# A change to a kernel

A Trainium2 kernel in Tile. Each change is traced through the code before it is run; then its result is given, and at the end why.

## The inputs

From the reference program:

~~~python
D_MODEL = 1024
BATCH = 1
SEQ = 1024
DEPTH = 2
DEC_BATCH = 8
DEC_SEQ = 1
PAST_LEN = 8192
PAGE_SIZE = 128
H_RET = 4
RET_DK = 128
RET_DV = 128
RET_W = H_RET * RET_DV
RET_CHUNK = 128
GM_GROUPS = 4
GM_CH = 128
GM_W = GM_GROUPS * GM_CH
GMLP_CHUNK = 128
MIX_W = RET_W + GM_W
IN_W = 4 * RET_W + 2 * GM_W
D_FF = 2048
CONV_W = 3
ROPE_BASE = 10000.0
EPS = 1e-6
kernel_name = "hybrid_retention_gmlp_convffn_step"
_drawn_inputs = setup_inputs
def setup_inputs(seed: int = 0) -> dict:
    key = jax.random.key(seed)
    ks = jax.random.split(key, 24)
    def nrm(k, shape, s):
        return jax.random.normal(k, shape, jnp.float32) * s
    D = D_MODEL
    return {
        "x_prompt": nrm(ks[0], (BATCH, SEQ, D), 1.0),
        "x_sample": nrm(ks[1], (DEC_BATCH, DEC_SEQ, D), 1.0),
        "state_ret": nrm(ks[2], (DEPTH, DEC_BATCH, H_RET, RET_DK, RET_DV), 0.5),
        "state_conv": nrm(ks[3], (DEPTH, DEC_BATCH, CONV_W - 1, 2 * D_FF), 1.0),
        "c_prompt": nrm(ks[4], (BATCH, D), 1.0),
        "c_sample": nrm(ks[5], (DEC_BATCH, D), 1.0),
        "w_ada": nrm(ks[6], (DEPTH, D, 6 * D), D ** -0.5),
        "b_ada": nrm(ks[7], (DEPTH, 6 * D), 0.01),
        "g_mix": 1.0 + nrm(ks[8], (DEPTH, D), 0.01),
        "w_in": nrm(ks[9], (DEPTH, D, IN_W), D ** -0.5),
        "ret_gn_gain": 1.0 + nrm(ks[10], (DEPTH, RET_W), 0.01),
        "gmlp_ln_gain": 1.0 + nrm(ks[11], (DEPTH, GM_W), 0.01),
        "w_s": nrm(ks[12], (DEPTH, GM_GROUPS, GMLP_CHUNK, GMLP_CHUNK), GMLP_CHUNK ** -0.5),
        "b_s": 1.0 + nrm(ks[13], (DEPTH, GM_GROUPS, GMLP_CHUNK), 0.1),
        "w_out": nrm(ks[14], (DEPTH, MIX_W, D), MIX_W ** -0.5),
        "g_ffn": 1.0 + nrm(ks[15], (DEPTH, D), 0.01),
        "w_up": nrm(ks[16], (DEPTH, D, 2 * D_FF), D ** -0.5),
        "conv_w": nrm(ks[17], (DEPTH, CONV_W, 2 * D_FF), CONV_W ** -0.5),
        "conv_b": nrm(ks[18], (DEPTH, 2 * D_FF), 0.01),
        "w_down": nrm(ks[19], (DEPTH, D_FF, D), D_FF ** -0.5),
        "g_final": 1.0 + nrm(ks[20], (D,), 0.01),
    }
def setup_inputs(seed=0):
    import zlib
    import numpy as np
    out = dict(_drawn_inputs(seed))
    spreads = {}
    factors = {'g_mix': 5.33,
     'ret_gn_gain': 8.0,
     'gmlp_ln_gain': 5.633,
     'g_ffn': 5.493,
     'conv_b': 7.856,
     'g_final': 5.91}
    for name, (base, spread) in spreads.items():
        noise = np.random.default_rng([zlib.crc32(name.encode()), seed]).standard_normal(out[name].shape)
        drawn = base * np.exp(spread * noise) if base else spread * noise
        out[name] = __import__('jax').numpy.asarray(drawn.astype(out[name].dtype))
    for name, factor in factors.items():
        out[name] = (out[name] * factor).astype(out[name].dtype)
    return out
~~~

## The kernel

This version passes the check below. Parts that the changes do not touch are left out, as marked.

~~~python
from contextlib import ExitStack
import concourse.bass as bass
import concourse.tile as tile
from concourse import mybir
from concourse._compat import with_exitstack
F32 = mybir.dt.float32
F32R = mybir.dt.float32r
I32 = mybir.dt.int32
ACTF = mybir.ActivationFunctionType
ALU = mybir.AluOpType
AX = mybir.AxisListType
DEPTH = 2
D = 1024
SEQ = 1024
NB = 8
T = SEQ + NB
CW = 344
NC3 = 3
KT = 8
DFF = 2048
EPS = 1e-6
PAST = 8192
SLOT = T + 2
NSLOT = 23
QW = CW // 4
RS = 64.0 / 9.0
GAMMA = [1.0 - 2.0 ** (-5.0 - h) for h in range(4)]
P_GMIX, P_GFFN, P_GN, P_LN, P_CW, P_CB, P_ADA, P_W00, P_B0, NPAR = 0, 8, 16, 20, 24, 120, 152, 200, 204, 208
OUT_GROUPS = ((0, 1, 4), (5, 2), (3, 6, 7))
DOWN_GROUPS = ((0, 1), (2, 3), (4, 5), (6, 7), (8, 9, 10), (11, 12), (13, 14, 15))
DOWN_AFTER = {2: 0, 4: 1, 6: 2, 8: 3, 11: 4, 15: 5}
GROUPS3 = ((0, 1, 2), (3, 4, 5), (6, 7))
ORDER = (2, 0, 1)
RAW = 2
BUDGET = 2
ADA = (1, 0, 2, 3, 4, 5)
KB = 1.31
class Task:
    def __init__(self, gen, after, prio):
        self.gen, self.after, self.prio = gen, after, prio
        self.ready, self.done = 0, False
class Side:
    def __init__(self):
        self.q, self.now = [], 0
    def add(self, gen, after=(), prio=1):
        t = Task(gen, tuple(after), prio)
        i = 0
        while i < len(self.q) and self.q[i].prio <= prio:
            i += 1
        self.q.insert(i, t)
        return t
# ... lines 52 to 64 left out
    def drain(self, *tasks):
        while not all(t.done for t in tasks):
            self.tick(0.5)
# ... lines 68 to 73 left out
):
    nc = tc.nc
    cp = ctx.enter_context(tc.tile_pool(name="const", bufs=1))
    lp = ctx.enter_context(tc.tile_pool(name="layer", bufs=1))
    tp = ctx.enter_context(tc.tile_pool(name="slots", bufs=NSLOT))
    sp = ctx.enter_context(tc.tile_pool(name="small", bufs=2))
    pb = ctx.enter_context(tc.tile_pool(name="pbank", bufs=8, space=bass.MemoryType.PSUM))
    dp = ctx.enter_context(tc.tile_pool(name="dram", bufs=2, space=bass.MemoryType.DRAM))
    side = Side()
    count = [0]
    def slot(name, dt=F32):
        count[0] += 1
        return tp.tile([128, SLOT], dt, tag="t", name=f"{name}_{count[0]}")
    def bank(name):
        count[0] += 1
        return pb.tile([128, 512], F32, tag="bank", name=f"{name}_{count[0]}")
    def big():
        return bank("big")
    def sps():
        return bank("side")
    def small(shape, name, bufs=2):
        count[0] += 1
        return sp.tile(shape, F32, tag=name, name=f"{name}_{count[0]}", bufs=bufs)
    def v3(t, off=0):
        return t[:, off:off + T].rearrange("p (c n) -> p c n", c=NC3)
    ident = cp.tile([128, 128], F32, name="ident")
    ones_m = cp.tile([128, 32], F32, name="ones_m")
    qms = [cp.tile([128, 8, 32], F32, name=f"qm{i}") for i in range(1)]
    tri = cp.tile([128, 128], F32, name="tri")
    dec = cp.tile([128, 16], F32, name="dec")
    pars = cp.tile([128, DEPTH, NPAR], F32, name="pars")
    gf = cp.tile([128, 8], F32, name="gf")
    X = cp.tile([128, KT, T], F32, name="X")
    XS = cp.tile([128, KT, NB], F32, name="XS")
    ACS = cp.tile([128, KT, NB], F32, name="ACS")
    Hh = cp.tile([128, KT, T + 2], F32R, name="Hh")
    Hl = cp.tile([128, KT, T + 2], F32R, name="Hl")
    Hhf = Hh.bitcast(F32)
    vrows = cp.tile([128, DEPTH, 4, NB], F32, name="vrows")
    craw = slot("craw")[:, 0:256].rearrange("p (k b) -> p k b", k=KT)
    scond = cp.tile([128, KT, 32], F32, name="scond")
    pieces, units = [], []
    for l in range(DEPTH):
        def add(*aps):
            pieces.extend(aps)
            units.append(len(aps))
        def head(h):
            return [w_in[l, m] for m in (8 + h, 4 + h, h, 12 + h)]
        def group(g):
            return [w_in[l, 20 + g], w_in[l, 16 + g]]
        def rows(w, groups):
            o = 0
            for g in groups:
                yield [w[l, o + i] for i in range(len(g))]
                o += len(g)
# ... lines 129 to 147 left out
    def split(t, n):
        hi, lo = slot("hi", F32R), slot("lo", F32R)
        nc.scalar.activation(out=hi[:, 0:n], in_=t[:, 0:n], func=ACTF.Copy)
        nc.vector.tensor_tensor(out=lo[:, 0:n], in0=t[:, 0:n], in1=hi.bitcast(F32)[:, 0:n], op=ALU.subtract)
        return hi, lo
    class Weights:
        def __init__(self):
            self.raw, self.split = {}, {}
            self.issued = self.started = self.done = self.n = self.unit = 0
        def issue(self, upto):
            while self.issued < min(upto, len(pieces)):
                t = slot("raw")
                nc.sync.dma_start(out=t[:, 0:1024], in_=pieces[self.issued])
                self.raw[self.issued] = t
                self.issued += 1
        def high(self):
            i = self.started
            self.issue(i + 1)
            hi = slot("hi", F32R)
            nc.scalar.activation(out=hi[:, 0:1024], in_=self.raw[i][:, 0:1024], func=ACTF.Copy)
            self.split[i] = [hi]
            self.started += 1
            self.issue(self.started + RAW)
        def low(self):
            i = self.done
            lo = slot("lo", F32R)
            nc.vector.tensor_tensor(
                out=lo[:, 0:1024], in0=self.raw.pop(i)[:, 0:1024], in1=self.split[i][0].bitcast(F32)[:, 0:1024],
                op=ALU.subtract)
            self.split[i].append(lo)
            self.done += 1
        def prepare(self):
            if self.started == self.done:
                self.high()
            self.low()
        def ahead(self):
            if self.done < self.started:
                self.low()
            if self.unit < len(units) and self.started < min(self.n + units[self.unit], len(pieces)):
                self.high()
        def get(self, lazy=0):
            k = units[self.unit]
            while self.done < self.n + k - lazy:
                self.prepare()
            r = range(self.n, self.n + k)
            self.n += k
            self.unit += 1
            return r
        def __getitem__(self, i):
            while self.done <= i:
                self.prepare()
            return self.split[i]
        def tile(self, unit, t):
            hi, lo = self[unit[t // 8]]
            c = (t % 8) * 128
            return hi[:, c:c + 128], lo[:, c:c + 128]
    W = Weights()
    def mm3(out, whi, wlo, rhi, rlo, start, stop):
        nc.tensor.matmul(out, whi, rhi, start=start, stop=False)
        nc.tensor.matmul(out, whi, rlo, start=False, stop=False)
        nc.tensor.matmul(out, wlo, rhi, start=False, stop=stop)
    def chunk(c, last=0):
        n = CW + (last if c == NC3 - 1 else 0)
        return n, slice(c * CW, c * CW + n)
    def cols(c):
        return slice(c * CW, (c + 1) * CW)
    def unit(evac, R):
        u = W.get()
        a, b = None, small([128, 1], "wb", 4)
        for c in range(NC3):
            n, s = chunk(c, 2)
            ps = big()
            for k in range(KT):
                hi, lo = W.tile(u, k)
# ... lines 222 to 234 left out
    def joint(evacs, norms, order, ready, R):
        u = W.get()
        ab = [(slot("row"), small([128, 1], "wb", 4)) for _ in evacs]
        for o, c in enumerate(order):
            n, s = chunk(c, 2)
            for i, (a, b) in enumerate(ab):
                ready(c, i)
                ps = big()
                for k in range(KT):
                    hi, lo = W.tile(u, i * 8 + k)
# ... lines 245 to 255 left out
    def partial(acts, gt, first):
        u = W.get(lazy=1)
        K = len(acts)
        for m in range(KT):
            i = 0
            for c in range(NC3):
                ps = big()
                for k, (ah, al) in enumerate(acts):
                    hi, lo = W.tile(u, m * K + k)
# ... lines 265 to 280 left out
    def rsqrt(x, y, t):
        tt, stt = nc.vector.tensor_tensor, nc.vector.scalar_tensor_tensor
        nc.vector.tensor_scalar(
            out=y.bitcast(I32), in0=x.bitcast(I32), scalar1=-0.5, scalar2=float(0x5F1FFFF9),
            op0=ALU.mult, op1=ALU.add)
        tt(out=t, in0=y, in1=y, op=ALU.mult)
        stt(out=t, in0=t, scalar=-0.703952253, in1=x, op0=ALU.mult, op1=ALU.mult)
        stt(out=y, in0=t, scalar=0.703952253 * 2.38924456, in1=y, op0=ALU.add, op1=ALU.mult)
        tt(out=t, in0=y, in1=y, op=ALU.mult)
        tt(out=t, in0=t, in1=x, op=ALU.mult)
        stt(out=t, in0=t, scalar=-10.0 / 3.0, in1=t, op0=ALU.add, op1=ALU.mult)
        stt(out=y, in0=t, scalar=5.0, in1=y, op0=ALU.add, op1=ALU.mult)
    def squares(c, ms, hold, add=True, t=None):
        n = CW if c < 2 else CW - NB
        t = v3(slot("sq")) if t is None else t
        o, x = t[:, 0:len(ms), 0:n], X[:, ms[0]:ms[-1] + 1, c * CW:c * CW + n]
        nc.scalar.activation(out=o, in_=x, func=ACTF.Square)
        hold.append(t)
        if add and len(hold) == 2:
            a, b = hold
            nc.vector.tensor_tensor(out=a[:, :, 0:n], in0=a[:, :, 0:n], in1=b[:, :, 0:n], op=ALU.add)
    def add_squares(c, hold, gate=None):
        n = CW if c < 2 else CW - NB
        a, _, d = hold
        tt = nc.vector.tensor_tensor
        tt(out=a[:, 0:2, 0:n], in0=a[:, 0:2, 0:n], in1=d[:, 0:2, 0:n], op=ALU.add)
        if c == 2:
            if gate is not None:
                g = small([128, KT, NB], "gs")
                tt(out=g, in0=ACS, in1=gate[:, :, 1:9], op=ALU.mult)
                tt(out=XS, in0=XS, in1=g, op=ALU.add)
            q = small([128, KT, NB], "gs")
            nc.scalar.activation(out=q, in_=XS, func=ACTF.Square)
            for j, ms in enumerate(((0, 1, 2), (3, 4, 5), (6, 7))):
                nc.vector.tensor_reduce(
                    out=a[:, j, n:CW], in_=q[:, ms[0]:ms[-1] + 1].rearrange("p m b -> p b m"), axis=AX.X, op=ALU.add)
        return [a[:, 0], a[:, 1], a[:, 2]]
    def inv_rms(rows):
        return root(sums(rows))
    def sums(rows):
        ps = sps()
        for i, a in enumerate(rows):
            for j in range(4):
                nc.tensor.matmul(
                    ps[32 * j:32 * j + 32, 0:QW], ones_m, a[:, j * QW:(j + 1) * QW], start=(i == 0),
                    stop=(i == len(rows) - 1), tile_position=(0, 32 * j))
        return ps
    def root(ps):
        w = small([128, 3, QW], "rw", 1)
        nc.vector.tensor_scalar(
            out=w[:, 0], in0=ps[:, 0:QW], scalar1=EPS * RS, scalar2=None, op0=ALU.add)
        rsqrt(w[:, 0], w[:, 1], w[:, 2])
        return w[:, 1]
    def spread(w, js=range(4)):
        r = sps()
        for j in js:
            nc.tensor.matmul(
                r[:, j * QW:(j + 1) * QW], ident[:, 32 * j:32 * j + 1].to_broadcast([128, 128]), w,
                start=True, stop=True)
        return r
    def to_dram(w):
        rd = dp.tile([4, QW], F32, tag="rd", name=f"rd{count[0]}")
        nc.gpsimd.dma_start(out=rd, in_=w[0:128:32])
        return rd
    def from_dram(o, rd):
        nc.sync.dma_start(out=o, in_=rd.rearrange("j n -> (j n)")[0:o.shape[1]].partition_broadcast(128))
    def columns(B):
        b, t = B[:, :, 0:1].to_broadcast([128, KT, 2]), slice(T, T + 2)
        nc.scalar.activation(out=Hh[:, :, t], in_=b, func=ACTF.Copy)
        nc.vector.tensor_tensor(out=Hl[:, :, t], in0=b, in1=Hhf[:, :, t], op=ALU.subtract)
    def scaled(c, ms, A, late):
        n = CW if c < 2 else CW - NB
        s = slice(c * CW, c * CW + n)
        for m in ms:
            a, x = A[:, m, 0:1], X[:, m, s]
            nc.scalar.activation(out=Hh[:, m, s], in_=x, func=ACTF.Copy, scale=a)
            late.append(lambda x=x, a=a, m=m: nc.vector.scalar_tensor_tensor(
                out=Hl[:, m, s], in0=x, scalar=a, in1=Hhf[:, m, s], op0=ALU.mult, op1=ALU.subtract))
# ... lines 359 to 399 left out
        for ms in GROUPS3:
# ... lines 401 to 421 left out
    def rows_scale():
        R = slot("R")
        nc.gpsimd.memset(R[:, SEQ:T], 1.0)
        return R
    def final_partial(acts, gt, A, B=None, out=None):
        u = W.get(lazy=1)
        K = len(acts)
        norms = []
        R = None
        if out is None:
            R = rows_scale()
            columns(B)
        for o, c in enumerate(ORDER):
# ... lines 435 to 437 left out
            for ms in GROUPS3:
# ... lines 439 to 442 left out
                for i, (m, k) in enumerate(mk):
                    hi, lo = W.tile(u, m * K + k)
# ... lines 445 to 458 left out
                if out is None:
                    scaled(c, ms, A, late)
                squares(c, ms, hold, out is None or o < 2)
                if o == 0 and ms[0] == 0:
                    W[u[-1]]
# ... lines 464 to 478 left out
    class Ada:
        def __init__(self, l, mod):
            self.l, self.mod, self.raw, self.i = l, mod, {}, 0
        def issue(self, upto):
            while self.i < min(upto, 48):
                t = slot("ada")
                nc.sync.dma_start(out=t[:, 0:1024], in_=w_ada[self.l, ADA[self.i // 8], self.i % 8])
                self.raw[self.i] = t
                self.i += 1
        def part(self, p, ahead, by=2):
            mod = self.mod
            first = ADA.index(p) * 8
            self.issue(first + by)
            yield 2 if ahead else 9
            ps = sps()
            for k0 in range(0, KT, by):
                if ahead:
                    self.issue(first + min(k0 + by + ahead, KT))
                for k in range(k0, k0 + by):
                    w = self.raw.pop(first + k)
                    for j in range(4):
                        nc.tensor.matmul(
                            ps[32 * j:32 * j + 32, 0:256], scond[:, k, :], w[:, j * 256:(j + 1) * 256],
                            start=(k == 0), stop=(k == KT - 1), tile_position=(0, 32 * j))
                if not ahead:
                    self.issue(first + min(k0 + 2 * by, KT))
                yield 3 if ahead or k0 + by == KT else 9
            t = small([128, 256], "adat", 1)
            nc.scalar.activation(out=t, in_=ps[:, 0:256], func=ACTF.Copy)
            yield 4.5
            ps = sps()
            for n in range(2):
                nc.tensor.transpose(ps[:, n * 128:(n + 1) * 128], t[:, n * 128:(n + 1) * 128], ident)
            src = ps[:, 0:256].rearrange("p (n j b) -> p j n b", n=2, j=4)[:, :, :, 0:9]
            bias = pars[:, self.l, P_ADA + p * 8:P_ADA + (p + 1) * 8].rearrange("p (j n) -> p j n", n=2)
            nc.vector.tensor_tensor(
                out=mod[p].rearrange("p (j n) b -> p j n b", n=2), in0=src,
                in1=bias.unsqueeze(3).to_broadcast([128, 4, 2, 9]), op=ALU.add)
            if p in (0, 3):
                sh = mod[p]
                nc.vector.tensor_tensor(
                    out=sh[:, :, 1:9], in0=sh[:, :, 1:9], in1=sh[:, :, 0:1].to_broadcast([128, 8, 8]),
                    op=ALU.subtract)
            if p in (1, 4):
                g0 = P_GMIX if p == 1 else P_GFFN
                gb = pars[:, self.l, g0:g0 + 8].unsqueeze(2).to_broadcast([128, 8, 9])
                nc.vector.scalar_tensor_tensor(
                    out=mod[p], in0=mod[p], scalar=1.0, in1=gb, op0=ALU.add, op1=ALU.mult)
    mod = cp.tile([128, 7, 8, 9], F32, name="mod")
    mods = [[mod[:, p if p < 5 else 5 + l] for p in range(6)] for l in range(DEPTH)]
    adas = [Ada(l, mods[l]) for l in range(DEPTH)]
    def col(l, c):
        return pars[:, l, c:c + 1]
    def halves(src, evac):
        pss = [sps(), sps()]
        for q in range(8):
            nc.tensor.transpose(
                pss[q // 4][:, q % 4 * 128:(q % 4 + 1) * 128], src[:, q * 128:(q + 1) * 128], ident)
        for hf, ps in enumerate(pss):
            evac(hf, ps)
# ... lines 539 to 560 left out
    class Head:
        def __init__(self, l, h, R, cos, sin):
            self.l, self.h, self.R, self.cos, self.sin = l, h, R, cos, sin
            self.tasks = []
        def rope_evac(self, ps, name):
            q, b = ps
            sw = slot(name + "s")
            nc.scalar.activation(out=q[:, 0:T], in_=q[:, 0:T], func=ACTF.Identity, bias=b)
            nc.scalar.activation(out=sw[0:64, 0:T], in_=q[64:128, 0:T], func=ACTF.Copy)
            nc.scalar.activation(out=sw[64:128, 0:T], in_=q[0:64, 0:T], func=ACTF.Copy)
            self.sw = sw
            return q
        def rope(self, q, sw):
            nc.vector.tensor_tensor(out=q[:, 0:T], in0=q[:, 0:T], in1=self.cos[:, 0:T], op=ALU.mult)
            nc.vector.tensor_tensor(out=sw[:, 0:T], in0=sw[:, 0:T], in1=self.sin[:, 0:T], op=ALU.mult)
            nc.vector.tensor_tensor(out=q[:, 0:T], in0=q[:, 0:T], in1=sw[:, 0:T], op=ALU.add)
        def evac_v(self, ps):
            self.v, b = ps
            nc.scalar.activation(out=self.v[:, 0:T], in_=self.v[:, 0:T], func=ACTF.Identity, bias=b)
            self.tasks.append(side.add(self.task_v()))
        def evac_k(self, ps):
            self.k = self.rope_evac(ps, "k")
            self.tasks.append(side.add(self.task_k(self.sw), after=self.tasks))
        def evac_q(self, ps):
            self.q = self.rope_evac(ps, "q")
            self.tasks.append(side.add(self.task_q(self.sw), after=self.tasks))
        def evac_g(self, ps):
            self.g, b = ps
            nc.scalar.activation(out=self.g[:, 0:T], in_=self.g[:, 0:T], func=ACTF.Silu, bias=b)
            self.tasks.append(side.add(self.task_o(), after=self.tasks))
        def evacs(self):
            return [self.evac_v, self.evac_k, self.evac_q, self.evac_g]
        def task_v(self):
            self.vt = slot("vt")
            yield 3
            def ev(hf, ps):
                nc.scalar.activation(out=self.vt[:, hf * 512:(hf + 1) * 512], in_=ps, func=ACTF.Copy)
# ... lines 598 to 603 left out
            vd = dp.tile([8, 128], F32, tag="vd", name=f"vd{self.l}{self.h}")
# ... lines 605 to 612 left out
        def task_k(self, sw):
# ... lines 614 to 618 left out
            def ev(hf, ps):
                nc.scalar.activation(
                    out=kt[:, hf * 512:(hf + 1) * 512], in_=ps, func=ACTF.Identity, scale=dec[:, h:h + 1])
# ... lines 622 to 628 left out
            S = self.S[:, 0:1024].rearrange("p (c e) -> p c e", c=8)
# ... lines 630 to 643 left out
            yield 3.5
            nc.gpsimd.dma_start(out=rp_o[self.l, h], in_=S[:, 7])
            s0 = self.S0[:, 0:1024]
            nc.vector.scalar_tensor_tensor(out=s0, in0=s0, scalar=GAMMA[h], in1=vb, op0=ALU.mult, op1=ALU.add)
            yield 2
            nc.gpsimd.dma_start(
                out=rs_o[self.l, h], in_=self.S0[:, 0:1024].rearrange("p (b e) -> p b e", b=8))
        def task_q(self, sw):
            h = self.h
            qm = qms[0]
            yield 2
            self.rope(self.q, sw)
            yield 4
            nc.vector.tensor_copy(qm.rearrange("p b n -> p (b n)")[:, 0:232:33], self.q[:, SEQ:T])
            at = slot("at")
            pss = [sps(), sps()]
            for q in range(8):
                t = slice(q * 128, (q + 1) * 128)
                nc.tensor.matmul(
                    pss[q // 4][:, q % 4 * 128:(q % 4 + 1) * 128], self.k[:, t], self.q[:, t], start=True, stop=True)
            for hf, ps in enumerate(pss):
                nc.vector.scalar_tensor_tensor(
                    out=at[:, hf * 512:(hf + 1) * 512].rearrange("p (c i) -> p c i", c=4),
                    in0=ps.rearrange("p (c i) -> p c i", c=4), scalar=dec[:, 12 + h:13 + h],
                    in1=tri.unsqueeze(1).to_broadcast([128, 4, 128]), op0=ALU.mult, op1=ALU.mult)
            ps = sps()
            for b in range(8):
                j = b // 2
                nc.tensor.matmul(
                    ps[32 * j:32 * j + 32, 0:128], qm[:, b], self.S0[:, b * 128:(b + 1) * 128],
                    start=(b % 2 == 0), stop=(b % 2 == 1), tile_position=(0, 32 * j))
            self.os = small([128, 128], "os")
            nc.scalar.activation(out=self.os, in_=ps[:, 0:128], func=ACTF.Copy)
            yield 3.5
            self.o = slot("o")
            pss = [sps(), sps()]
            for c in range(8):
                t = slice(c * 128, (c + 1) * 128)
                out = pss[c // 4][:, c % 4 * 128:(c % 4 + 1) * 128]
                nc.tensor.matmul(out, at[:, t], self.vt[:, t], start=True, stop=(c == 0))
                if c:
                    nc.tensor.matmul(out, self.q[:, t], self.S[:, (c - 1) * 128:c * 128], start=False, stop=True)
            for hf, ps in enumerate(pss):
                nc.scalar.activation(out=self.o[:, hf * 512:(hf + 1) * 512], in_=ps, func=ACTF.Copy)
            yield 1
            yield 0.3
            yield from row_norm(self.o, self.os, (2, 1), (dec[:, 8 + h:9 + h], dec[:, 4 + h:5 + h]))
            yield 4.5
        def task_o(self):
            l, h = self.l, self.h
            mix = slot("mix")
            gain = col(l, P_GN + h)
            yield 2
            def ev(hf, ps):
                s = slice(hf * 512, (hf + 1) * 512)
                nc.vector.scalar_tensor_tensor(
                    out=mix[:, s], in0=ps, scalar=gain, in1=self.g[:, s], op0=ALU.mult, op1=ALU.mult)
            ps = sps()
            nc.tensor.transpose(ps[:, 0:128], self.os, ident)
            halves(self.o, ev)
            for j in range(4):
                nc.vector.scalar_tensor_tensor(
                    out=mix[:, SEQ + 2 * j:SEQ + 2 * j + 2], in0=ps[:, 34 * j:34 * j + 2], scalar=gain,
                    in1=self.g[:, SEQ + 2 * j:SEQ + 2 * j + 2], op0=ALU.mult, op1=ALU.mult)
            self.mix = split(mix, T)
    class Group:
        def __init__(self, l, g, R, wst, bsb):
            self.l, self.g, self.R, self.wst, self.bsb = l, g, R, wst, bsb
            self.tasks = []
        def evac_vv(self, ps):
            self.vv, b = ps
            nc.scalar.activation(out=self.vv[:, 0:T], in_=self.vv[:, 0:T], func=ACTF.Gelu_apprx_tanh, bias=b)
            self.tasks.append(side.add(self.task_v()))
        def evac_u(self, ps):
            self.u, b = ps
            nc.scalar.activation(out=self.u[:, 0:T], in_=self.u[:, 0:T], func=ACTF.Gelu_apprx_tanh, bias=b)
            self.tasks.append(side.add(self.task_s(), after=self.tasks))
        def evacs(self):
            return [self.evac_vv, self.evac_u]
        def task_v(self):
            l, g = self.l, self.g
            self.vn = slot("vn")
            yield 2.5
            def ev(hf, ps):
                nc.scalar.activation(out=self.vn[:, hf * 512:(hf + 1) * 512], in_=ps, func=ACTF.Copy)
            ps = sps()
            nc.tensor.transpose(ps[:, 0:128], self.vv[:, T - 128:T], ident)
            halves(self.vv, ev)
            vr = small([128, 128], "os")
            nc.scalar.activation(out=vr, in_=ps[:, 0:128], func=ACTF.Copy)
            yield 0.8
            yield from row_norm(self.vn, vr, (1, 4.5))
            yield 5.5
            ps = sps()
            nc.tensor.transpose(ps[:, 0:128], vr, ident)
            self.ss = small([128, 8], "ss")
            vo = vrows[:, l, g]
            nc.vector.tensor_scalar(out=vo, in0=ps[:, 120:128], scalar1=col(l, P_LN + g), scalar2=None, op0=ALU.mult)
            nc.vector.tensor_scalar(
                out=self.ss, in0=vo, scalar1=col(l, P_W00 + g), scalar2=col(l, P_B0 + g),
                op0=ALU.mult, op1=ALU.add)
        def task_s(self):
            l, g = self.l, self.g
            mix = slot("mix")
            yield 1
            pss = [sps(), sps()]
            for q in range(8):
                t = slice(q * 128, (q + 1) * 128)
                nc.tensor.matmul(
                    pss[q // 4][:, q % 4 * 128:(q % 4 + 1) * 128], self.vn[:, t], self.wst[:, g], start=True, stop=True)
            for hf, ps in enumerate(pss):
                s = slice(hf * 512, (hf + 1) * 512)
                nc.vector.scalar_tensor_tensor(
                    out=mix[:, s].rearrange("p (c i) -> p c i", c=4), in0=ps.rearrange("p (c i) -> p c i", c=4),
                    scalar=col(l, P_LN + g), in1=self.bsb[:, g].unsqueeze(1).to_broadcast([128, 4, 128]),
                    op0=ALU.mult, op1=ALU.add)
            yield 2.5
            nc.vector.tensor_tensor(out=mix[:, 0:SEQ], in0=mix[:, 0:SEQ], in1=self.u[:, 0:SEQ], op=ALU.mult)
            nc.vector.tensor_tensor(out=mix[:, SEQ:T], in0=self.ss, in1=self.u[:, SEQ:T], op=ALU.mult)
            self.mix = split(mix, T)
    class Ffn:
        def __init__(self, l, R, cbs, acol):
            self.l, self.R, self.cbs, self.acol = l, R, cbs, acol
            self.f, self.tasks = {}, {}
        def get(self, *ps):
            side.drain(*[self.tasks[p] for p in ps])
            return [tuple(t[:, 0:T] for t in self.f.pop(p)) for p in ps]
        def conv(self, ps, i):
            l = self.l
            w = [col(l, P_CW + 32 * t + i) for t in range(3)]
            c = slot("c")
            nc.gpsimd.memset(c[:, T:SLOT], 0.0)
            a, b = ps
            nc.scalar.activation(out=a[:, 0:T], in_=a[:, 0:T], func=ACTF.Identity, bias=b)
            nc.scalar.activation(
                out=c[:, 0:T], in_=a[:, 0:T], func=ACTF.Identity, scale=w[2], bias=col(l, P_CB + i))
            nc.scalar.activation(out=self.acol[:, i], in_=a[:, SEQ - 2:T], func=ACTF.Copy)
            return a, c
        def taps(self, ac, i):
            a, c = ac
            w = [col(self.l, P_CW + 32 * t + i) for t in range(3)]
            for off, wt in ((1, w[1]), (2, w[0])):
                nc.vector.scalar_tensor_tensor(
                    out=c[:, off:off + T], in0=a[:, 0:T], scalar=wt, in1=c[:, off:off + T],
                    op0=ALU.mult, op1=ALU.add)
                yield 1.5
            nc.vector.scalar_tensor_tensor(
                out=c[:, SEQ:T], in0=a[:, SEQ:T], scalar=w[2], in1=self.cbs[:, i], op0=ALU.mult, op1=ALU.add)
            return c
        def evac_a(self, ps, p):
            ac = self.conv(ps, p)
            def rest():
                yield 3
                self.c1 = yield from self.taps(ac, p)
                nc.scalar.activation(out=self.c1[:, 0:T], in_=self.c1[:, 0:T], func=ACTF.Silu)
            self.first = side.add(rest())
        def evac_b(self, ps, p):
            ac = self.conv(ps, 16 + p)
            def rest():
                yield 3.5
                c1, c2 = self.c1, (yield from self.taps(ac, 16 + p))
                yield 2.5
                nc.vector.tensor_tensor(out=c2[:, 0:T], in0=c2[:, 0:T], in1=c1[:, 0:T], op=ALU.mult)
                hi, lo = slot("ahi", F32R), slot("alo", F32R)
                nc.scalar.activation(out=hi[:, 0:T], in_=c2[:, 0:T], func=ACTF.Copy)
                yield 2.5
                nc.vector.tensor_tensor(
                    out=lo[:, 0:T], in0=c2[:, 0:T], in1=hi.bitcast(F32)[:, 0:T], op=ALU.subtract)
                self.f[p] = (hi, lo)
            self.tasks[p] = side.add(rest(), after=[self.first])
        def evacs(self, p):
            return [lambda ps: self.evac_a(ps, p), lambda ps: self.evac_b(ps, p)]
    with tc.manual_schedule():
        nc.sync.dma_start(out=craw, in_=cT)
        nc.gpsimd.dma_start(out=ident, in_=ident_d)
        nc.gpsimd.dma_start(out=pars, in_=par.rearrange("l p n -> p l n"))
        nc.gpsimd.dma_start(out=tri, in_=cmask)
        nc.gpsimd.dma_start(out=dec, in_=cdec)
        for t in qms:
            nc.gpsimd.memset(t, 0.0)
        nc.gpsimd.dma_start(out=gf, in_=gfin)
        nc.gpsimd.dma_start(out=XS, in_=xT[:, :, SEQ:T])
        nc.vector.memset(ones_m, RS / D)
        nc.scalar.activation(out=scond, in_=craw, func=ACTF.Silu)
        def load_x(c, ms=slice(0, KT)):
            s = slice(c * CW, (c + 1) * CW)
            nc.sync.dma_start(out=X[:, ms, s], in_=xT[:, ms, s])
        A, B = mods[0][1], mods[0][0]
        for ms in GROUPS3:
            load_x(0, slice(ms[0], ms[-1] + 1))
        W.issue(2)
        halves_t = [slot("ada") for _ in range(KT)]
        for h in range(2):
            for k, t in enumerate(halves_t):
                hs = slice(h * 512, (h + 1) * 512)
                nc.sync.dma_start(out=t[:, hs], in_=w_ada[0, 1, k][:, hs])
        adas[0].i = KT
        R = rows_scale()
        holds = [[], [], []]
        for ms in GROUPS3:
            squares(0, ms, holds[0])
        def norm0():
            rows = add_squares(0, holds[0])
            yield
            ps = sums(rows)
            yield
            w = root(ps)
            yield
            r = spread(w)
            yield
            nc.scalar.activation(out=R[:, 0:CW], in_=r[:, 0:CW], func=ACTF.Copy)
        ns = [norm0()] + [norm(c, holds[c], R, A, B, dma=False) for c in (1, 2)]
        def operands(c):
            for ms in GROUPS3:
                late = []
                scaled(c, ms, A, late)
                for f in late:
                    f()
        def chunk_squares(c):
            for ms in GROUPS3:
                squares(c, ms, holds[c])
        def steps(g, n=1):
            for _ in range(n):
                next(g, None)
        wm = slot("wm", F32R)
        nc.vector.tensor_copy(wm[:, 0:512], ones_m[:, 0:1].to_broadcast([128, 512]))
        wps = sps()
        def warm(n):
            for _ in range(n):
                nc.tensor.matmul(wps, wm[:, 0:128], wm[:, 0:512], start=True, stop=True)
        def piece(ps, h, k):
            for j in range(4):
                nc.tensor.matmul(
                    ps[32 * j:32 * j + 32, 0:128], scond[:, k, :],
                    halves_t[k][:, h * 512 + j * 128:h * 512 + (j + 1) * 128], start=(k == 0), stop=(k == KT - 1),
                    tile_position=(0, 32 * j))
        def half_out(ps):
            t = small([128, 256], "adat", 1)[:, 0:128]
            nc.scalar.activation(out=t, in_=ps[:, 0:128], func=ACTF.Copy)
            return t
        def half_scale(h, t):
            ms = range(4 * h, 4 * h + 4)
            hs = slice(4 * h, 4 * h + 4)
            ps = sps()
            nc.tensor.transpose(ps[:, 0:128], t, ident)
            b0 = P_ADA + KT + 4 * h
            nc.vector.tensor_tensor(
                out=A[:, hs], in0=ps[:, 0:128].rearrange("p (j b) -> p j b", j=4)[:, :, 0:9],
                in1=pars[:, 0, b0:b0 + 4].unsqueeze(2).to_broadcast([128, 4, 9]), op=ALU.add)
            nc.vector.scalar_tensor_tensor(
                out=A[:, hs], in0=A[:, hs], scalar=1.0,
                in1=pars[:, 0, P_GMIX + 4 * h:P_GMIX + 4 * h + 4].unsqueeze(2).to_broadcast([128, 4, 9]),
                op0=ALU.add, op1=ALU.mult)
            for m in ms:
                late = []
                scaled(0, [m], A, late)
                late[0]()
        warm(42)
        W.prepare()
        W.prepare()
        steps(ns[0])
        ph = [sps(), sps()]
        for k in range(KT):
            piece(ph[0], 0, k)
            warm(1)
        load_x(1)
        load_x(2)
        W.issue(3)
        adas[0].issue(16)
        shift = adas[0].part(0, 8)
        u = list(W.get())
        ab = [(slot("row"), small([128, 1], "wb", 4)) for _ in range(2)]
        t = half_out(ph[0])
        piece(ph[1], 1, 0)
        half_scale(0, t)
        piece(ph[1], 1, 1)
        piece(ph[1], 1, 2)
        pu = [big(), big()]
        def first0(i, k):
            hi, lo = W.tile(u, i * 8 + k)
            mm3(pu[i][:, 0:CW], hi, lo, Hh[:, k, 0:CW], Hl[:, k, 0:CW], k == 0, k == KT - 1)
        for k in range(4):
            first0(0, k)
            piece(ph[1], 1, 3 + k)
            if k == 1:
                steps(ns[0])
        first0(1, 0)
        piece(ph[1], 1, 7)
        t = half_out(ph[1])
        first0(1, 1)
        half_scale(1, t)
        first0(1, 2)
        first0(1, 3)
        operands(1)
        chunk_squares(2)
        steps(ns[2])
        W.prepare()
        u += list(W.get())
        for i in range(2):
            for k in range(4, KT):
                first0(i, k)
            nc.scalar.activation(out=ab[i][0][:, 0:CW], in_=pu[i][:, 0:CW], func=ACTF.Copy)
        def first(c, i, between=None):
            n, s = chunk(c, 2)
            ps = big()
            a, b = ab[i]
            for k in range(KT):
                if between is not None:
                    between(k)
                hi, lo = W.tile(u, i * 8 + k)
                mm3(ps[:, 0:n], hi, lo, Hh[:, k, s], Hl[:, k, s], k == 0, k == KT - 1)
            nc.scalar.activation(out=a[:, cols(c)], in_=ps[:, 0:CW], func=ACTF.Copy)
            if c == NC3 - 1:
                nc.scalar.activation(out=b, in_=ps[:, CW:CW + 1], func=ACTF.Copy)
        operands(2)
        first(1, 0)
        first(1, 1)
        steps(ns[2])
        ab.append((slot("row"), small([128, 1], "wb", 4)))
        first(0, 2)
        steps(shift, 5)
        steps(ns[2])
        steps(ns[0])
        def meanwhile(k):
            if k == 3:
                steps(shift, 2)
                steps(ns[2])
                columns(B)
                chunk_squares(1)
                steps(ns[1])
        first(1, 2, meanwhile)
        steps(ns[0])
        W.high()
        first(2, 0)
        steps(ns[0])
        steps(ns[1])
        W.low()
        first(2, 1)
        steps(ns[1], 2)
        def scaled_rows(i):
            a, _ = ab[i]
            nc.vector.tensor_tensor(out=a[:, 0:T], in0=a[:, 0:T], in1=R[:, 0:T], op=ALU.mult)
            return ab[i]
        for l in range(DEPTH):
            mod = mods[l]
            gt1, gt2 = mod[2], mod[5]
            cos, sin = slot("cos"), slot("sin")
            nc.sync.dma_start(out=cos[:, 0:T], in_=rope[0])
            nc.sync.dma_start(out=sin[:, 0:T], in_=rope[1])
            wst = lp.tile([128, 4, 128], F32, tag="la", name=f"wst{l}")
            bsb = lp.tile([128, 4, 128], F32, tag="lb", name=f"bsb{l}")
            nc.sync.dma_start(out=wst, in_=wsT[l])
            nc.sync.dma_start(out=bsb, in_=bs[l].partition_broadcast(128))
            heads = [Head(l, h, R, cos, sin) for h in range(4)]
            grps = [Group(l, g, R, wst, bsb) for g in range(4)]
            def run_units(ev):
                for e in ev:
                    unit(e, R)
            def mixes(ks):
                objs = [(heads + grps)[k] for k in ks]
                side.drain(*[o.tasks[-1] for o in objs])
                return [tuple(t[:, 0:T] for t in o.mix) for o in objs]
            ev = heads[0].evacs()
            if l == 0:
                ev[0](scaled_rows(0))
                ev[1](scaled_rows(1))
                first(2, 2, lambda k: side.tick(KB / 3))
                ev[2](scaled_rows(2))
                del ev[:3]
            else:
                joint(ev[:2], norms, ORDER, lambda c, i: side.drain(norms[0]), R)
                del ev[:2]
            nc.gpsimd.affine_select(
                out=wst, in_=wst, pattern=[[0, 4], [1, 128]], channel_multiplier=-1, base=0,
                compare_op=ALU.is_ge, fill=0.0)
            ada_t = {}
            if l == 0:
                for p in range(2, 6):
                    ada_t[p] = side.add(adas[0].part(p, 2), after=list(ada_t.values())[-1:], prio=2)
            run_units(ev)
            run_units(heads[1].evacs())
            run_units(grps[0].evacs())
            run_units(grps[1].evacs())
            if l == 0:
                side.drain(ada_t[2])
            partial(mixes(OUT_GROUPS[0]), gt1, True)
            for h in (2, 3):
                run_units(heads[h].evacs())
            for g in (2, 3):
                run_units(grps[g].evacs())
            partial(mixes(OUT_GROUPS[1]), gt1, False)
            a = mixes(OUT_GROUPS[2])
            if l == 0:
                side.drain(*ada_t.values())
            sc = slot("sconv")
            scv = sc[:, 0:512].rearrange("p (r i b) -> p r i b", r=2, b=8)
            nc.gpsimd.dma_start(out=scv, in_=s_conv[l])
            nc.gpsimd.dma_start(out=ncs0_o[l], in_=s_conv[l, :, 1])
            cbs = lp.tile([128, 32, 8], F32, tag="la", name=f"cbs{l}")
            acol = lp.tile([128, 32, 10], F32, tag="lb", name=f"acol{l}")
            def bc(c0):
                return pars[:, l, c0:c0 + 32].unsqueeze(2).to_broadcast([128, 32, 8])
            nc.gpsimd.tensor_tensor(out=cbs, in0=scv[:, 0], in1=bc(P_CW), op=ALU.mult)
            nc.gpsimd.tensor_tensor(out=scv[:, 1], in0=scv[:, 1], in1=bc(P_CW + 32), op=ALU.mult)
            nc.gpsimd.tensor_tensor(out=cbs, in0=cbs, in1=scv[:, 1], op=ALU.add)
            nc.gpsimd.tensor_tensor(out=cbs, in0=cbs, in1=bc(P_CB), op=ALU.add)
            R, norms = final_partial(a, gt1, mod[4], mod[3])
            ffn = Ffn(l, R, cbs, acol)
            nxt = None
            for p in range(16):
                if p == 0:
                    joint(ffn.evacs(0), norms, ORDER, lambda c, i: side.drain(norms[0]), R)
                    if l + 1 < DEPTH:
                        for q in ADA:
                            nxt = side.add(adas[l + 1].part(q, 0, 4), after=[nxt] if nxt else [], prio=2)
                else:
                    run_units(ffn.evacs(p))
                if p in DOWN_AFTER:
                    partial(ffn.get(*DOWN_GROUPS[DOWN_AFTER[p]]), gt2, p == 2)
            if nxt:
                side.drain(nxt)
            nc.gpsimd.dma_start(out=acol_o[l], in_=acol)
            fs = ffn.get(*DOWN_GROUPS[-1])
            if l + 1 < DEPTH:
                R, norms = final_partial(fs, gt2, mods[l + 1][1], mods[l + 1][0])
            else:
                _, norms = final_partial(fs, gt2, gf, out=yT)
        nc.gpsimd.dma_start(out=vr_o, in_=vrows)
        side.drain(*norms)
def kernel(**inputs):
    import numpy as np
    import concourse.bacc as _bacc
    import concourse.tile as _tile
    from concourse import mybir as _mybir
    from concourse.bass_utils import run_bass_kernel_spmd as _run
    a = {k: np.asarray(v) for k, v in inputs.items()}
    f32 = np.float32
    L = DEPTH
    def feat(x):
        return np.moveaxis(x.reshape(x.shape[:-1] + (-1, 128)), -1, -2)
    x_all = np.concatenate([a["x_prompt"][0], a["x_sample"][:, 0]], 0)
    xT = x_all.T.reshape(8, 128, T).transpose(1, 0, 2)
    c_all = np.concatenate([a["c_prompt"], a["c_sample"], np.zeros((23, D), f32)], 0)
    cT = c_all.T.reshape(8, 128, 32).transpose(1, 0, 2)
    def cols(w):
        m = w.shape[2] // 128
        return w.reshape(L, 8, 128, m, 128).transpose(0, 3, 2, 1, 4).reshape(L, m, 128, 1024)
    def rows(w, groups):
        t = w.reshape(L, -1, 128, 8, 128)
        o = np.concatenate([t[:, list(g)].transpose(0, 3, 1, 2, 4).reshape(L, -1, 128, 128) for g in groups], 1)
        return o.reshape(L, -1, 8, 128, 128).transpose(0, 1, 3, 2, 4).reshape(L, -1, 128, 1024)
    w_ada = a["w_ada"].reshape(L, 8, 128, 6, 1024).transpose(0, 3, 1, 2, 4)
    s_ret = a["state_ret"].transpose(0, 2, 3, 1, 4)
    s_conv = a["state_conv"].reshape(L, NB, 2, 32, 128).transpose(0, 4, 2, 3, 1)
    wsT = a["w_s"].transpose(0, 3, 1, 2)
    par = np.concatenate([
        feat(a["g_mix"]), feat(a["g_ffn"]), feat(a["ret_gn_gain"]), feat(a["gmlp_ln_gain"]),
        feat(a["conv_w"]).transpose(0, 2, 1, 3).reshape(L, 128, 96), feat(a["conv_b"]), feat(a["b_ada"]),
        np.repeat(a["w_s"][:, None, :, 0, 0], 128, 1), np.repeat(a["b_s"][:, None, :, 0], 128, 1),
    ], 2)
    arg = (f32(-np.log(10000.0)) * np.arange(64, dtype=f32) / f32(64)).astype(f32)
    freq = np.exp(arg.astype(np.float64)).astype(f32)
    pos = np.concatenate([np.arange(SEQ), np.full(NB, PAST)]).astype(f32)
    ang = (pos[None, :] * freq[:, None]).astype(f32)
    cos, sin = np.cos(ang.astype(np.float64)).astype(f32), np.sin(ang.astype(np.float64)).astype(f32)
    rope = np.stack([np.concatenate([cos, cos], 0), np.concatenate([-sin, sin], 0)])
    i = np.arange(128, dtype=np.float64)
    g = np.array(GAMMA, np.float64)
    s = 128.0 ** -0.5
    cmask = i[:, None] <= i[None, :]
    qd = g[None, :] ** (i[:, None] + 1.0)
    cdec = np.concatenate([
        s * g[None, :] ** (127.0 - i[:, None]), qd, RS * qd * qd, s * g[None, :] ** -(i[:, None] + 1.0)], 1)
    ident = np.eye(128)
    ins = {
        "xT": xT, "cT": cT, "w_in": cols(a["w_in"]), "w_out": rows(a["w_out"], OUT_GROUPS), "w_up": cols(a["w_up"]),
        "w_down": rows(a["w_down"], DOWN_GROUPS), "w_ada": w_ada, "s_ret": s_ret, "s_conv": s_conv, "wsT": wsT,
        "bs": a["b_s"], "par": par, "gfin": feat(a["g_final"]),
        "rope": rope.astype(f32), "cmask": cmask.astype(f32), "cdec": cdec.astype(f32), "ident": ident.astype(f32),
    }
    outs = {
        "yT": (128, 8, T), "acol": (L, 128, 32, 10), "ncs0": (L, 128, 32, NB), "rp": (L, 4, 128, 128),
        "rs": (L, 4, 128, NB, 128), "vr": (128, L, 4, NB),
    }
    nc = _bacc.Bacc("TRN2", target_bir_lowering=False, num_devices=1)
    arrays, args = {}, []
    for name, v in ins.items():
        v = np.ascontiguousarray(v)
        arrays[f"in_{name}"] = v
        args.append(nc.dram_tensor(f"in_{name}", v.shape, _mybir.dt.from_np(v.dtype), kind="ExternalInput").ap())
    for name, shape in outs.items():
        args.append(nc.dram_tensor(f"out_{name}", shape, F32, kind="ExternalOutput").ap())
# ... lines 1136 to 1152 left out
~~~

## The check

Each version is built for the chip and then run in the instruction-level simulator with its race detector on. The run must end, and the outputs must be finite and agree with the reference within bounds. A version can fail by a data race, a semaphore race, a deadlock, NaN or inf, wrong values, a read of memory that it has not written, or a refusal by the build. The simulator fills memory that was never written with NaN and refuses most reads of bytes that still belong to an earlier tile. Tile gives a tile its slot at its first write; tiles of one tag take their slots in the order in which the code first writes them, while other ready work may be reordered; a deadlock over slots is found when the kernel is built.

## Change 1, to the kernel above

~~~diff
--- before.py
+++ after.py
@@ -841,7 +841,7 @@
         R = rows_scale()
         holds = [[], [], []]
         for ms in GROUPS3:
-            squares(0, ms, holds[0])
+            squares(0, ms, holds[0], t=X[:, ms[0]:ms[-1] + 1, CW:2 * CW])
         def norm0():
             rows = add_squares(0, holds[0])
             yield
@@ -898,7 +898,7 @@
                 late = []
                 scaled(0, [m], A, late)
                 late[0]()
-        warm(42)
+        warm(4)
         W.prepare()
         W.prepare()
         steps(ns[0])
~~~

### Trace

1. The diff, hunk by hunk.
   - Hunk 1: the three `squares(0, ms, holds[0])` calls now pass `t=X[:, ms[0]:ms[-1] + 1, CW:2 * CW]`. The squares of chunk 0 go to X columns 344..687 of k-tiles 0..2, 3..5 and 6..7, not to three "t" slots.
   - Hunk 2: `warm(42)` becomes `warm(4)`, with fewer dummy matmuls into `wps`.

2. Shapes and legality. For c=0, n = CW = 344. `o, x = t[:, 0:len(ms), 0:n], X[:, ms[0]:ms[-1] + 1, c * CW:c * CW + n]` gives [128,3,344], [128,3,344] and [128,2,344]. Source columns 0..343 and destination columns 344..687 are disjoint. ScalarE reads and writes SBUF in F32, which is legal. After the second call, `a[:, :, 0:n]` adds X tiles 3..5 onto tiles 0..2 in columns 344..687, all 3 wide. This closes cleanly.

3. Does anything load X columns 344..687 before the squares? The start issues only `load_x(0, ...)`. `load_x(1)` and `load_x(2)` stand after the `piece(ph[0], 0, k)` loop. So the scratch is free when the squares are written.

4. Is the scratch finished with when `load_x(1)` is traced? The generator `norm0` is followed by hand:
   - The first `steps(ns[0])`, after two `W.prepare()`, runs `rows = add_squares(0, holds[0])` and stops at the first yield. With c=0 it adds `d[:, 0:2, 0:n]` onto `a[:, 0:2, 0:n]`, then returns `[a[:, 0], a[:, 1], a[:, 2]]`. These are views of X tiles 0, 1, 2, columns 344..687.
   - `load_x(1)` follows: `nc.sync.dma_start(out=X[:, ms, s], in_=xT[:, ms, s])` with s = 344..687 and all 8 k-tiles. It overwrites those views.
   - The second `steps(ns[0])` is in the `first0(0, k)` loop at `if k == 1:`. Only there does `ps = sums(rows)` run.
   
   So the matmuls in `sums` are traced after the load. Tile's tracking orders the load behind the adds and the matmuls behind the load. They therefore read raw x of chunk 1, not the sums of squares. It is an ordered read of the wrong contents, not a race.

5. What value results? `sums` contracts `ones_m` = RS/D = 7.111/1024 = 0.00694 with three raw tiles. Each column is 0.00694 times the sum of 384 standard normals (spread about 19.6), hence a spread of about 0.136 around zero. EPS*RS = 7e-6 does not lift it. About half of 344 columns are negative.

6. Does `rsqrt` stay finite on a negative input? It forms y's bits as -0.5*int(x) + 0x5F1FFFF9, where the constant is 1595932665. For x = -0.25 the bits are 0xBE800000, int32 -1098907648; half negated is 549453824; the sum is 2145386489, which fits int32 and is 0x7FE0.... Exponent all ones and mantissa nonzero is a NaN. The NaN band is sums from 2139095041 to 2147483647, that is x from about -0.75 to -0.1875. At spread 0.136 the lower bound is 1.38 sigma, so about 8% of columns, near 28 of 344, land there. Inputs nearer zero overflow int32, whose handling need not be known.

7. Does the NaN travel? `tt(out=t, in0=y, in1=y)` and the later steps keep NaN. `spread(w)` multiplies by identity columns, and a NaN times 0 in the contraction stays NaN. `R[:, 0:CW]` receives it, and `scaled_rows` multiplies `a[:, 0:T]` by R for v, k and q. It reaches the layer's outputs.

8. Does the X data itself survive? The final writer of columns 344..687 is `load_x(1)`, before `operands(1)` and `chunk_squares(1)`. Only the chunk-0 norm is damaged.

9. Could the new wait close a cycle? The sync queue's `load_x(1)` now waits for the VectorE adds, which wait for ScalarE squares of `load_x(0)`, issued earlier on sync. No loop arises, and three fewer slots are claimed.

10. Does `warm(4)` matter? `wps` is never read in the printed lines; each matmul has `start=True, stop=True`. The Trainium skill describes warm-up as a clock-rate effect, so only time changes.

11. Weighing. The certain fault on every schedule is `sums(rows)` reading X after `load_x(1)`. Negative mean squares then yield NaN bit patterns in `rsqrt`, which come before any comparison of finite values. The forecast is NaN on the way; merely wrong finite values is the lesser alternative.

Verdict before the run: it produces NaN or inf (chance of passing: 2 in 100).

### Result

The version produced NaN or inf.

~~~text
NonfiniteError: rw_58_538 has 4928 nan elements, 44.76744186046512%
~~~

## Trying a fix

Steps 4 and 5 found it. `rw_58_538` is `root`'s tile: 4928 of 128 × 86 elements is 154 of 344 columns on 32 partitions each. The repair must trace `sums` before `load_x(1)`; dropping the step at `k == 1` keeps every later `norm0` step in place.

~~~diff
--- before.py
+++ after.py
@@ -902,5 +902,5 @@
         W.prepare()
         W.prepare()
-        steps(ns[0])
+        steps(ns[0], 2)
         ph = [sps(), sps()]
         for k in range(KT):
@@ -926,6 +926,4 @@
             first0(0, k)
             piece(ph[1], 1, 3 + k)
-            if k == 1:
-                steps(ns[0])
         first0(1, 0)
         piece(ph[1], 1, 7)
~~~

The `sums` matmuls now read the squares in X, and `load_x(1)` waits for them before it overwrites the columns. The sums bank lives from before `ph[0]`, so one more of the eight PSUM banks is held until the old place of `sums`; about six are live there. The order of `root` calls on the single `rw` buffer is unchanged, so a deadlock is unlikely. TensorE waits for the adds, which need nothing from later matmuls. Chance of passing: 88 in 100.

The patched version passed the check.

The run confirms the cure: both hunks of the change stay and the check passes, though the patched version was not run on a chip. In queue order the `ph[0]` pieces now stand behind `sums` and its wait for the adds, and `load_x(1)` waits for those matmuls. "about six are live there" is too many: at `k == 1` the traced uses keep three, the sums bank, `ph[1]` and `pu[0]`.

## Why change 1 failed

An ordered read returns the latest write in program order; the rule comes from Tile's tracking of accesses. Before the change the same load order was safe because the squares sat in `slot("sq")` tiles, which `load_x(1)` does not write. A chip would run the same order and be harmed.

The trace in hindsight. The forecast was right, and step 4 decided it: `load_x(1)` is traced between `add_squares` and `sums`. Step 5's spread of 0.136 and step 6's band of -0.75 to -0.1875 recompute correctly.

Step 6 is right that negative inputs nearer zero overflow int32 and that the verdict does not need their handling, but the size of the failure depends on it. It is false where it writes the sum 2145386489 as 0x7FE0...: that integer is 0x7FDFFFF9, and only rounding to fp32 gives 0x7FE00000; both are NaN patterns. The band alone gives about 28 of 344 columns, far fewer than were hit, so most NaN came from the overflowing inputs, for example x = -0.05, where the sum is about 2155452818. Saturation at 0x7FFFFFFF, also a NaN pattern, is a likely reading.

The failing run settles that NaN is already in the `rw` tile, before `spread`. The patched version keeps the scratch in X and `warm(4)`, so neither was a fault in itself. No deciding step rested on left-out lines.

To carry over. When scratch is moved into a buffer that a later load fills, follow the generator's yields to the last reader of the scratch, views included, and check that the load is traced after it, not merely after the last writer.
